# A change to a kernel

A Trainium2 kernel in Tile. Each change is traced through the code before it is run; then its result is given, and at the end why.

## The inputs

From the reference program:

~~~python
D_MODEL = 2048
BATCH = 1
SEQ = 256
DEPTH = 1
ATT_HEADS = 16
ATT_KV_HEADS = 2
HEAD_DIM = 64
ATT_WIDTH = ATT_HEADS * HEAD_DIM
KV_WIDTH = ATT_KV_HEADS * HEAD_DIM
GROUP = ATT_HEADS // ATT_KV_HEADS
WINDOW = 128
BLOCK = 128
ROT_DIM = HEAD_DIM // 4
ROPE_THETA = 500000.0
HG_HEADS = 8
HG_EXPAND = 128
HG_HEAD_V = 128
HG_F_WIDTH = HG_HEADS * HG_EXPAND
HG_V_WIDTH = HG_HEADS * HG_HEAD_V
CHUNK = 64
N_LB = DEPTH + 1
FFN_HIDDEN = ((8 * D_MODEL // 3 + 255) // 256) * 256
N_MOD = 6
IN_COLS = ATT_WIDTH + 2 * KV_WIDTH + 2 * HG_F_WIDTH + 2 * HG_V_WIDTH + 2 * D_MODEL
EPS = 1e-6
DEPTH_2 = 2
N_MIXERS = 2
GRID_W = 64
N_META = 16
NORM_EPS = 1e-6
ATTN_HEADS = 16
ATTN_KV_HEADS = 8
ATTN_GROUP = ATTN_HEADS // ATTN_KV_HEADS
ATTN_HEAD_DIM = 128
ATTN_WIDTH = ATTN_HEADS * ATTN_HEAD_DIM
ATTN_KV_WIDTH = ATTN_KV_HEADS * ATTN_HEAD_DIM
ATTN_IN = 2 * ATTN_WIDTH + 2 * ATTN_KV_WIDTH
Q_BLOCK = 128
ROPE_THETA_2 = 10000.0
ROPE_AXIS_DIM = ATTN_HEAD_DIM // 2
GLA_HEADS = 4
def setup_inputs(seed=0):
    out = dict(first_inputs(seed))
    for name, value in second_inputs(seed + 1).items():
        if name != "x":
            out[name + "_2"] = value
    return out
def setup_inputs(seed=0):
    import zlib
    import numpy as np
    out = dict(_drawn_inputs(seed))
    spreads = {}
    factors = {'hg_lower_bounds': 2.785,
     'attn_q_norm_2': 8.0,
     'attn_k_norm_2': 8.0,
     'gla_o_norm_2': 26.086,
     'post_norm_2': 2.746}
    for name, (base, spread) in spreads.items():
        noise = np.random.default_rng([zlib.crc32(name.encode()), seed]).standard_normal(out[name].shape)
        drawn = base * np.exp(spread * noise) if base else spread * noise
        out[name] = __import__('jax').numpy.asarray(drawn.astype(out[name].dtype))
    for name, factor in factors.items():
        out[name] = (out[name] * factor).astype(out[name].dtype)
    return out
~~~

## The kernel

This version passes the check below. Parts that the changes do not touch are left out, as marked.

~~~python
from contextlib import ExitStack
import concourse.bass as bass
import concourse.tile as tile
from concourse import mybir
from concourse._compat import with_exitstack
F32 = mybir.dt.float32
F32R = mybir.dt.float32r
I32 = mybir.dt.int32
U8 = mybir.dt.uint8
AF = mybir.ActivationFunctionType
ALU = mybir.AluOpType
AX = mybir.AxisListType
PSUM = bass.MemoryType.PSUM
D = 2048
S = 256
META = 16
T2 = S + META
KT = D // 128
HID = 5632
FGROUPS = [16, 16, 12]
CW = 1024
KG = [2, 2, 2, 2, 2, 2, 4]
KP = [2, 2, 2, 2, 2, 2, 2]
G1 = 28
GF = 6
G2 = 6
TF = S + 2
QSTEP = 2.0
KEYS2 = "k0 v0 k1 k2 v1 k3 k4 v2 k5 k6 v3 k7"
ORDER2 = [(t[0], int(t[1])) for t in KEYS2.split()]
_q, _r = 0, [("v", n) for n in range(8) if ("v", n) not in ORDER2] + [
    ("g", n) for n in range(16)]
for _i in range(48 - len(ORDER2)):
    if _q < 16 and _i >= _q * QSTEP:
        ORDER2.append(("q", _q))
        _q += 1
    else:
        ORDER2.append(_r.pop(0))
SEQ3 = "w0 v0 w1 v1 w2 g0 v2 w3 g1 v3 g2 g3"
ORDER3 = [("l", 0, 0)]
for _t in SEQ3.split():
    for _w, _n in dict(w=(("q", 2), ("k", 2)), v=(("v", 4),), g=(("g", 4),))[_t[0]]:
        ORDER3 += [(_w, int(_t[1]), _i) for _i in range(_n)]
NSLOT = 22
NT1 = 12
NT2 = 5
NRAW = 5
NADA = 5
C1 = 21
HG0 = 5
RATE0 = 0.01
LAG = 2
MID = ()
NHOLD = 5
NSPLIT = 3
AHEAD = 4.0
AHEADA = 3.0
SLACK = 1.0
HOP = dict(pe=0.2, dve=0.1, act=0.3)
RATES = (0.7, 0.55, 0.85, 0.2)
FORCE = 2.0
_VCOLS = {}
_n = 0
for _name, _w in [("c", 16), ("bada", 96), ("gpm", 16), ("gqm", 16), ("gpf", 16), ("gqf", 16),
                  ("hglb", 16), ("hgn", 1), ("pre", 32), ("post", 32), ("qn", 1), ("kn", 1),
                  ("gkb", 16), ("gon", 4), ("sink", 16)]:
    _VCOLS[_name] = (_n, _w)
    _n += _w
NVEC = _n
_FCOLS = {}
_n = 0
for _name, _w in [("ident", 128), ("ones", 128), ("perm1", 128), ("cos2", T2),
# ... lines 73 to 75 left out
NFC = _n
NUC = 7 * 64 + 128 + 64
def _tile_chunks(ap, nk):
    kc = nk if nk <= 8 else nk // 2
    return [ap[:, k0 * 128:(k0 + kc) * 128] for k0 in range(0, nk, kc)]
def _mod_flow():
    flow, j0 = [], 0
    for g, p in zip(KG, KP):
        pe = [("pe", j0, p, i) for i in range(4 * p)]
        dve = [("dve", s, j, half) for j in range(j0 + p, j0 + g) for s in range(2)
               for half in range(2)]
        at = [((i + 1.0) / len(l), n, x) for n, l in enumerate((dve, pe))
              for i, x in enumerate(l)]
        flow.append([x for _, _, x in sorted(at)])
        j0 += g
    return flow
# ... lines 92 to 114 left out
class Clock:
    def __init__(self):
        self.t = dict(pe=0.0, dve=0.0, act=0.0, dma=0.0)
        self.uses = {}
        self.end = 0.0
        self.table = None
    @staticmethod
    def span(ap):
        dims = list(ap.ap)
        p, lo = divmod(ap.offset, dims[0][0] or 1 << 30)
        return (ap.tensor.name, lo, lo + sum((n - 1) * s for s, n in dims[1:]) + 1, p,
                p + dims[0][1])
    def issue(self, key, cost, outs, ins):
        t = self.t[key]
        spans = [(self.span(o), True) for o in outs] + [(self.span(i), False) for i in ins]
        for (name, lo, hi, p, q), write in spans:
            for l, h, w, k, end, a, b in self.uses.get(name, ()):
                if l < hi and lo < h and a < q and p < b and (w or write):
                    t = max(t, end + (HOP.get(k, 0.0) if k != key else 0.0))
        end = t + cost
# ... lines 135 to 138 left out
        for (name, lo, hi, p, q), write in spans:
            u = [e for e in self.uses.get(name, ())
                 if e[4] > old and not (e[2] == write and e[3] == key and lo <= e[0]
                                        and e[1] <= hi and p <= e[5] and e[6] <= q)]
            u.append((lo, hi, write, key, end, p, q))
            self.uses[name] = u
        self.end = max(self.end, end)
    def follow(self, tile, before):
        ends = [e[4] for e in self.uses.pop(before, ())]
        if ends:
            self.uses[tile] = [(0, 1 << 30, True, None, max(ends), 0, 128)]
TABLES = {AF.Sigmoid: ("sig",), AF.Tanh: ("sig", "exp"), AF.Exp: ("exp",), AF.Ln: ("ln",),
          AF.Sin: ("sin",), AF.Sqrt: ("sqrt",)}
class Timed:
    def __init__(self, engine, clock, key, cost):
        self.engine, self.clock, self.key, self.cost = engine, clock, key, cost
    def __getattr__(self, name):
        f = getattr(self.engine, name)
        def issue(*args, **kw):
# ... lines 158 to 166 left out
            if self.key == "act":
                sets = TABLES.get(kw.get("func"))
                if sets and self.clock.table not in sets:
                    self.clock.table = sets[0]
                    cost += 1.28
# ... lines 172 to 176 left out
def body(ctx, tc, a, out, dbg=None):
    nc = tc.nc
    ctx.enter_context(tc.manual_schedule())
    cst = ctx.enter_context(tc.tile_pool(name="cst", bufs=1))
    wraw = ctx.enter_context(tc.tile_pool(name="wraw", bufs=NRAW))
    whp = ctx.enter_context(tc.tile_pool(name="whp", bufs=NSPLIT))
    wlp = ctx.enter_context(tc.tile_pool(name="wlp", bufs=NSPLIT))
    sm = ctx.enter_context(tc.tile_pool(name="sm", bufs=4))
    slp = ctx.enter_context(tc.tile_pool(name="slp", bufs=NSLOT))
    t1p = ctx.enter_context(tc.tile_pool(name="t1p", bufs=NT1))
    t2p = ctx.enter_context(tc.tile_pool(name="t2p", bufs=NT2))
    ps = ctx.enter_context(tc.tile_pool(name="ps", bufs=8, space=PSUM))
    rings = {}
    def taken(pool, n, tile):
        r = rings.setdefault(pool, [])
        r.append(tile.tensor.name)
        if len(r) > n:
            clock.follow(r[-1], r[-1 - n])
        return tile
    def bank(name):
        return ps.tile([128, 512], F32, tag="b", name=name)
    def slot(name, dt=F32):
        return slp.tile([128, 4 * T2], dt, tag="s", name=name)
    def slot4(name, dt=F32):
        return slot(name, dt)[:, :4 * S].rearrange("p (a t) -> p a t", a=4)
    def tiles(name, n, T, dt=F32):
        sl = {}
        class Lazy:
            def __getitem__(self, i):
                if i // 4 not in sl:
                    sl[i // 4] = slot(f"{name}{i // 4}", dt)
                return sl[i // 4][:, (i % 4) * T:(i % 4 + 1) * T]
            def two(self, i):
                return sl[i // 4][:, (i % 4) * T:(i % 4 + 2) * T].rearrange(
                    "p (a t) -> p a t", a=2)
        return Lazy()
    def t1(name="t1", T=S):
        return t1p.tile([128, T2], F32, tag="t", name=name)[:, :T]
    def t2(name="t2", n=2, T=S):
        return t2p.tile([128, 2 * T2], F32, tag="t", name=name)[:, :n * T].rearrange(
            "p (a t) -> p a t", a=n)
    def small(name, n):
        return sm.tile([128, n], F32, tag=name, name=name)
    clock = Clock()
    TE = Timed(nc.tensor, clock, "pe", lambda n, kw: n / 2400.0 * (
        4.0 if "lhsT" in kw and kw["lhsT"].dtype == F32 else 1.0) + 0.0025 if n > 16 else 0.11)
    VE = Timed(nc.vector, clock, "dve", lambda n, kw: max(0.07 + n / 960.0, 0.13))
    SE = Timed(nc.scalar, clock, "act", lambda n, kw: 0.1 + n / 1200.0)
    SY = Timed(nc.sync, clock, "dma", lambda n, kw: n * 512 / 390e3)
# ... lines 226 to 229 left out
    def dump(name, ap):
        if dbg and name in dbg:
            SY.dma_start(out=dbg[name], in_=ap)
    vec = cst.tile([128, NVEC], F32, name="vec")
    fc = cst.tile([128, NFC], F32, name="fc")
    uc = cst.tile([128, NUC], U8, name="uc")
# ... lines 236 to 238 left out
    def load_x():
        t = slot("x")
        SY.dma_start(out=t, in_=a["xt"][len(x) // 4])
        xs.append(t)
        x.extend(t[:, i * T2:(i + 1) * T2] for i in range(4))
    for _ in range(4):
        load_x()
    def V(name, i=0, n=1):
        o, w = _VCOLS[name]
        return vec[:, o + i:o + i + n]
    def C(name, i=0, n=None):
        o, w = _FCOLS[name]
        n = w - i if n is None else n
        return fc[:, o + i:o + i + n]
    ident = C("ident")
    ones = C("ones")
    identr = cst.tile([128, 128], F32R, name="identr")
    maskr = cst.tile([128, 2 * 128], F32R, name="maskr")
    hh = [cst.tile([128, T2], F32R, name=f"hh{k}") for k in range(KT)]
    hl = [cst.tile([128, T2], F32R, name=f"hl{k}") for k in range(KT)]
    mod = cst.tile([128, 6 * KT], F32, name="mod")
    ada2 = cst.tile([128, 1], F32, name="ada2")
    gcol = cst.tile([128, 4, KT], F32, name="gcol")
    r2 = cst.tile([128, T2], F32, name="r2")
    eps1 = cst.tile([128, 1], F32, name="eps1")
    spare1 = cst.tile([128, 1], F32, name="spare1")
# ... lines 265 to 268 left out
    def raw_tile(name):
        return taken("raw", NRAW, wraw.tile([128, CW], F32, tag="raw", name=name))
    def dma_chunks(upto):
        while ptr["dma"] < min(upto, len(plan)):
            i = ptr["dma"]
            n = plan[i].shape[1]
            raws[i] = raw_tile("raw")
            SY.dma_start(out=raws[i][:, :n], in_=plan[i])
            ptr["dma"] += 1
    def split_hi(upto):
        while ptr["hi"] < min(upto, len(plan)):
            i = ptr["hi"]
            n = plan[i].shape[1]
            dma_chunks(i + 1)
            wh = taken("wh", NSPLIT, whp.tile([128, CW], F32R, tag="wh", name="wh"))
            SE.copy(wh[:, :n], raws[i][:, :n])
            splits[i] = [wh, None]
            ptr["hi"] += 1
    def split_lo(upto):
        while ptr["lo"] < min(upto, len(plan)):
            i = ptr["lo"]
            n = plan[i].shape[1]
            split_hi(i + 1)
            wl = taken("wl", NSPLIT, wlp.tile([128, CW], F32R, tag="wl", name="wl"))
            tt(out=wl[:, :n], in0=raws.pop(i)[:, :n], in1=splits[i][0][:, :n].bitcast(F32),
               op=ALU.subtract)
            splits[i][1] = wl
            ptr["lo"] += 1
    def next_chunk():
        i = ptr["use"]
        ptr["use"] += 1
        split_lo(i + 1)
        split_hi(i + NSPLIT)
        return splits.pop(i)
    def later_chunks():
        i = ptr["use"]
        split_lo(i + NSPLIT - 1)
        split_hi(i + NSPLIT)
        dma_chunks(i + NSPLIT + 1)
    def mm3(o, wh, wl, xh, xl, first, last, skip=False):
        kw = dict(skip_group_check=True) if skip else {}
        TE.matmul(o, lhsT=wh, rhs=xh, start=first, stop=False, **kw)
        TE.matmul(o, lhsT=wh, rhs=xl, start=False, stop=False, **kw)
        TE.matmul(o, lhsT=wl, rhs=xh, start=False, stop=last, **kw)
    bg = []
    st_ = dict(quota=0.0, rate=0.0)
    def spawn(gen, name=None):
        bg.append([name, gen, clock.end])
    def advance(item):
        clock.end = 0.0
        try:
            next(item[1])
        except StopIteration:
            bg.remove(item)
            return True
        item[2] = clock.end
        return clock.end > 0.0
    def bg_step(count=True):
        t = clock.t
        end = t["pe"]
        ready = lambda: t["dve"] < end + AHEAD and t["act"] < end + AHEADA
        for item in list(bg):
            if not ready():
# ... lines 332 to 336 left out
        st_["quota"] = min(st_["quota"] + st_["rate"], 4.0)
        if st_["quota"] >= 1.0 and (ready() or st_["quota"] >= FORCE):
            st_["quota"] -= 1.0
            later_step()
    done = set()
    def until(*keys):
        while any(k not in done for k in keys):
            yield 0.0
    held = dict(n=0, most=NHOLD)
    def acquire(n):
        while held["n"] + n > held["most"]:
            yield 0.0
        held["n"] += n
    def release(n):
        held["n"] -= n
    def settle(cond):
        slack = SLACK
        while not cond():
            moved = False
            for item in list(bg):
                if item[2] <= clock.t["pe"] + slack:
                    moved = advance(item) or moved
                    if cond():
                        return
            if not moved:
                slack += 1.0
                assert slack < 99.0, "work that waits for itself"
    def finish(*names):
        settle(lambda: not any(b[0] in names for b in bg))
    kept = [0, 0]
    needs = {}
    def keep(n, m=0):
        kept[0] += n
        kept[1] += m
    def fits(n, m=0):
        return kept[0] + n <= NT1 - 1 and kept[1] + m <= NT2
    def space(n):
        while not fits(n):
            yield 0.0
        keep(n)
    def room(evac, n):
        return evac not in needs or fits(*needs[evac](n))
    wave = dict(left=0, most=0)
    done.add("r2")
    def last_tiles(one):
        for n in range(KT - 1):
            one(n, False)
        ready_sqrt()
        finish("y")
        one(KT - 1, True)
    def run(nk, hi, lo, T, evac, n, last=False):
        wave["most"] -= 1
        settle(lambda: wave["left"] <= max(wave["most"], 0))
        acc = bank("acc")
        kc = nk if nk <= 8 else nk // 2
        for k0 in range(0, nk, kc):
            wh, wl = next_chunk()
            for kk in range(kc):
# ... lines 395 to 397 left out
                if kk in MID:
                    bg_step(False)
            if last and k0 + kc == nk:
                return evac(n, acc[:, :T])
            later_chunks()
            if k0 + kc == nk:
                settle(lambda: "r2" in done and room(evac, n))
                clock.end = 0.0
                evac(n, acc[:, :T])
            bg_step()
    def newton(v, r, t):
        stt(out=t, in0=r, scalar=-0.5, in1=v, op0=ALU.mult, op1=ALU.mult)
        tt(out=t, in0=t, in1=r, op=ALU.mult)
        stt(out=r, in0=t, scalar=1.5, in1=r, op0=ALU.add, op1=ALU.mult)
    def rsqrt(v, r, t):
        ts(out=t.bitcast(I32), in0=v.bitcast(I32), scalar1=1, scalar2=None,
           op0=ALU.arith_shift_right)
        ts(out=r.bitcast(I32), in0=t.bitcast(I32), scalar1=-1, scalar2=0x5F3759DF,
           op0=ALU.mult, op1=ALU.add)
        for _ in range(3):
            newton(v, r, t)
    def blocks(T):
        return [(o, min(128, T - o)) for o in range(0, T, 128)]
    def mean_eps(v, src, T, w, width):
        nf = T // 128 * w
        ts(out=v[:, :nf], in0=src[:, :nf], scalar1=1.0 / width, scalar2=1e-6, op0=ALU.mult,
           op1=ALU.add)
        m = T % 128
        if m:
            ts(out=v[:m, nf:nf + w], in0=src[:m, nf:nf + w], scalar1=1.0 / width, scalar2=1e-6,
               op0=ALU.mult, op1=ALU.add)
    def row_sums(st, sq, T, first, last):
        for i, (o, m) in enumerate(blocks(T)):
            TE.matmul(st[:m, i:i + 1], lhsT=sq[:, o:o + m], rhs=ones[:, 0:1],
                             start=(first and i == 0), stop=last, skip_group_check=True)
    def ready_sqrt():
        act(out=spare1, in_=eps1, func=AF.Sqrt)
    def rstd_rows(st, T, width, root=True):
        bl = blocks(T)
        n, m = len(bl), T % 128
        v, r, w = small("rv", 4), small("rr", 4), small("rw", 4)
        parts = [(128, slice(0, T // 128))] + ([(m, slice(n - 1, n))] if m else [])
# ... lines 440 to 458 left out
    def rstd_sums(accs, T, width, root=True):
        st = bank("st")
        for i, acc in enumerate(accs):
            row_sums(st, acc, T, i == 0, i == len(accs) - 1)
        return rstd_rows(st, T, width, root)
    def now(gen):
        while True:
            try:
                next(gen)
            except StopIteration as e:
                return e.value
    def head_sums(qt, i, nh, sq, T):
        for b, (o, m) in enumerate(blocks(T)):
            c = b * nh + i
            TE.matmul(qt[:m, c:c + 1], lhsT=sq[:, o:o + m], rhs=ones[:, 0:1], start=True,
                      stop=True)
    def rstd_tokens(qt, nh, T):
        n = len(blocks(T)) * nh
        v, r, w = small("hv", 24), small("hr", 24), small("hw", 24)
        if T % 128:
            VE.memset(v[:, :n], 1.0)
        mean_eps(v, qt, T, nh, 128)
        rsqrt(v[:, :n], r[:, :n], w[:, :n])
        return r
    def by_heads(r, nh, T):
        bk = bank("rbk")
        for i, (o, m) in enumerate(blocks(T)):
            TE.transpose(bk[:nh, o:o + m], r[:m, i * nh:(i + 1) * nh], ident[:m, :m])
        c = t1("rc", T)[:nh]
        SE.copy(c, bk[:nh, :T])
        return c
    def pair(hi, lo, t, scale=None):
        if scale is None:
            SE.copy(hi, t)
        else:
            SE.mul(hi, t, scale)
        yield 0.0
        pair_lo(hi, lo, t, scale)
        yield 0.34
    def pair_lo(hi, lo, t, scale=None):
        if scale is None:
            tt(out=lo, in0=t, in1=hi.bitcast(F32), op=ALU.subtract)
        else:
            stt(out=lo, in0=t, scalar=scale, in1=hi.bitcast(F32), op0=ALU.mult, op1=ALU.subtract)
    ada_raw = []
    ada_todo = []
    def modv(s, j, n=1):
        return mod[:, s * KT + j:s * KT + j + n]
    def ada_load():
        if ada_todo and len(ada_raw) < NADA:
            raw = slot("araw")[:, :CW]
            SY.dma_start(out=raw, in_=a["w_mod"][ptr["mod"]])
            ptr["mod"] += 1
            ada_raw.append((ada_todo.pop(0), raw))
    units = {}
    def ada_use():
        piece, raw = ada_raw.pop(0)
        if piece[0] == "dve":
            later_piece(*piece[1:], raw)
            return None
        _, j0, g, i = piece
        if i == 0:
            units[j0] = bank("ada")
        w, nq, kn = (128, 2, 4) if g == 1 else (g * 64, 4, 4 // g)
        for kk in range(kn):
            k = i * kn + kk
            for q in range(nq):
                TE.matmul(units[j0][32 * q:32 * q + 32, :w],
                          lhsT=V("c", k).to_broadcast([128, 32]),
                          rhs=raw[:, (kk * nq + q) * w:(kk * nq + q + 1) * w],
                          start=(k == 0), stop=(k == KT - 1), skip_group_check=True)
        return ada_columns(j0, g) if i == 4 * g - 1 else None
    def ada_columns(j0, g):
        w, n = (128, 64) if g == 1 else (g * 64, 128)
# ... lines 533 to 550 left out
    def later_load():
        if later_todo:
            s, j, half = later_todo.pop(0)
            raw = raw_tile("araw")
            SY.dma_start(out=raw, in_=a["w_adat"][(s - 2) * KT + j, :,
                                                       half * CW:(half + 1) * CW])
            later_raw.append((s, j, half, raw))
    def later_use():
        later_piece(*later_raw.pop(0))
    def later_piece(s, j, half, raw):
        m = modv(s, j)
        stt(out=raw, in0=raw, scalar=1.0, in1=cb[half], op0=ALU.mult, op1=ALU.mult,
            accum_out=ada2[:, half:half + 1] if half == 0 else m)
        if half == 0:
            return
        stt(out=m, in0=m, scalar=ada2[:, 0:1], in1=V("bada", s * KT + j), op0=ALU.add,
            op1=ALU.add)
        g = {1: (0, "gpm", 1.0), 2: (1, "gqm", 0.0), 4: (2, "gpf", 1.0), 5: (3, "gqf", 0.0)}.get(s)
        if g is not None:
            stt(out=gcol[:, g[0], j:j + 1], in0=m, scalar=g[2], in1=V(g[1], j), op0=ALU.add,
                op1=ALU.mult)
    def c_rows():
        cb.extend(slot("cb")[:, :CW] for _ in range(2))
        for i in range(2):
            SY.dma_start(out=cb[i], in_=a["c"][i * CW:(i + 1) * CW].partition_broadcast(128))
    def later_sets(*sets):
        later_todo.extend((s, j, h) for s in sets for j in range(KT) for h in range(2))
    def later_step():
        cost = 0.0
        if later_raw:
            later_use()
            cost = 1.3
        later_load()
        return cost
    def later_finish():
        while later_todo or later_raw:
            later_step()
    def shift_columns():
        for j in range(KT):
            SE.copy(hh[j][:, S:TF], modv(3, j).to_broadcast([128, 2]))
        yield 0.0
        for j in range(KT):
            tt(out=hl[j][:, S:TF], in0=modv(3, j).to_broadcast([128, 2]),
               in1=hh[j][:, S:TF].bitcast(F32), op=ALU.subtract)
            if j % 4 == 3:
                yield 0.3
    R = slice(META, T2)
    P = [slot4(f"P{g}") for g in range(2)]
# ... lines 599 to 602 left out
    def to_tokens(t, dst, key=None):
        vt = bank("vt")
        for b in range(2):
            TE.transpose(vt[:, b * 128:(b + 1) * 128], t[:, b * 128:(b + 1) * 128], ident)
        SE.copy(dst, vt[:, :256].rearrange("p (b d) -> p b d", b=2))
        done.add(key)
        yield 0.0
    def first_place(n):
        if n >= 24:
            n -= 24
            return pair_of(qr, n), aq_pair(n)
        kind, g = ((0, 0), (0, 1), (1, 0), (2, 0), (1, 1), (2, 1))[n // 4]
        i = n % 4
        t = (P, qh, ih)[kind][g][:, i:i + 2]
        return t, (f_pair, q_pair, i_pair)[kind](g, i, t)
    def pair_of(tl, n):
        tl[n]
        return tl.two(n)
    def f_pair(g, i, t):
        yield 0.0
        act(out=t, in_=t, func=AF.Sigmoid)
        done.add(("f", g, i))
        yield 0.0
    def q_pair(g, i, t):
        yield 0.0
        th = t2("th")
        act(out=th, in_=t, func=AF.Tanh, scale=0.5)
        yield 0.0
        stt(out=t, in0=th, scalar=1.0, in1=t, op0=ALU.add, op1=ALU.mult)
        done.add(("q", g, i))
        yield 0.6
    def i_pair(g, i, t):
        yield 0.0
        if i == 0:
            vtok[g] = slot(f"vtok{g}")[:, :1024].rearrange("p (h b d) -> p h b d", h=4, b=2)
        yield from to_tokens(t[:, 0], vtok[g][:, i], None)
        yield from to_tokens(t[:, 1], vtok[g][:, i + 1], ("i", g, i))
    def aq_pair(n):
        yield 0.0
        yield from rope1(n, qr[n], qr[n])
        yield from rope1(n + 1, qr[n + 1], qr[n + 1])
    hgn2 = cst.tile([128, 1], F32, name="hgn2")
    gon2 = cst.tile([128, 4], F32, name="gon2")
    hpi = cst.tile([128, 1], F32, name="hpi")
    lbt = cst.tile([128, 5, 8], F32, name="lbt")
    def later_constants():
        for i in range(0, NUC, 256):
            n = min(256, NUC - i)
            t = t1("mask")
            nc.scalar.dma_start(out=t[:, :n], in_=a["uc"][:, i:i + n])
            nc.gpsimd.tensor_copy(uc[:, i:i + n], t[:, :n])
        t = t1("mask")
        nc.scalar.dma_start(out=t, in_=a["amask"])
        SE.copy(maskr, t)
        SE.copy(identr, ident)
        ts(out=hgn2, in0=V("hgn"), scalar1=0.5, scalar2=None, op0=ALU.mult)
        ts(out=gon2, in0=V("gon", 0, 4), scalar1=0.5, scalar2=None, op0=ALU.mult)
        VE.memset(hpi, 1.5707963267948966)
        a0, a1 = V("hglb", 0, 8), V("hglb", 8, 8)
        tt(out=lbt[:, 0], in0=a0, in1=a1, op=ALU.max)
        tt(out=lbt[:, 1], in0=a0, in1=lbt[:, 0], op=ALU.subtract)
        tt(out=lbt[:, 2], in0=a1, in1=lbt[:, 0], op=ALU.subtract)
        act(out=lbt[:, 1:3], in_=lbt[:, 1:3], func=AF.Exp)
        tt(out=lbt[:, 3], in0=lbt[:, 1], in1=lbt[:, 2], op=ALU.add)
        VE.reciprocal(out=lbt[:, 3], in_=lbt[:, 3])
        tt(out=lbt[:, 3], in0=lbt[:, 3], in1=lbt[:, 1], op=ALU.mult)
        ts(out=lbt[:, 4], in0=lbt[:, 3], scalar1=-1.0, scalar2=1.0, op0=ALU.mult, op1=ALU.add)
    akv = slot4("akv")
    kr, vat, cos1, sin1 = (akv[:, i] for i in range(4))
    def angles():
        ang, trn = t1("ang"), t1("trn")
        posi = t1("posi").bitcast(I32)
        nc.scalar.dma_start(out=posi, in_=a["pos"].partition_broadcast(128))
        yield 0.0
        VE.tensor_copy(ang, posi)
        ts(out=ang, in0=ang, scalar1=C("invf"), scalar2=None, op0=ALU.mult)
        ts(out=trn, in0=ang, scalar1=0.15915494309189535, scalar2=12582912.0, op0=ALU.mult,
           op1=ALU.add)
        ts(out=trn, in0=trn, scalar1=12582912.0, scalar2=None, op0=ALU.subtract)
        yield 0.8
        for part in (6.25, 0.033203125, -1.7817820413520692e-05):
            stt(out=ang, in0=trn, scalar=-part, in1=ang, op0=ALU.mult, op1=ALU.add)
        ts(out=ang, in0=ang, scalar1=3.1415925, scalar2=-3.1415925, op0=ALU.min, op1=ALU.max)
        stt(out=trn, in0=ang, scalar=-1.0, in1=ang, op0=ALU.mult, op1=ALU.max)
        yield 1.6
        act(out=sin1, in_=ang, func=AF.Sin)
        act(out=cos1, in_=trn, func=AF.Sin, scale=-1.0, bias=hpi)
        done.add("angles")
        yield 0.0
    H1 = (lambda k: hh[k][:, :S]), (lambda k: hl[k][:, :S])
    def win(evac, n):
        run(KT, H1[0], H1[1], S, evac, n)
    ohh, ohl = tiles("ohh", 8, S, F32R), tiles("ohl", 8, S, F32R)
    oah, oal = tiles("oah", 8, S, F32R), tiles("oal", 8, S, F32R)
    def hgrn(g):
        if g:
            yield from until(("hgrn", g - 1))
        yield from until(*[(kind, g, i) for kind in "fqi" for i in (0, 2)])
        yield from acquire(2)
        Pg, q = P[g], qh[g]
        for i in range(4):
            n = g * 4 + i
            ts(out=Pg[:, i], in0=Pg[:, i], scalar1=lbt[:, 4, n:n + 1], scalar2=lbt[:, 3, n:n + 1],
               op0=ALU.mult, op1=ALU.add)
        key = slot4("key")
        S0 = slot("S0")[:, :1024].rearrange("p (h b t) -> p h b t", h=4, b=2)
        nc.gpsimd.memset(S0, 0.0)
        yield 0.8
        act(out=key, in_=Pg, func=AF.Copy, scale=-1.0, bias=1.0)
        act(out=Pg, in_=Pg, func=AF.Ln)
        dump(f"logf{g}", Pg)
        yield 0.0
        S8 = S0.rearrange("p h b t -> p (h b) t")
        def own_scores():
            out_ = []
            for pr in range(2):
                sb = bank("hgs")
                for i in range(4):
                    hd, b = pr * 2 + i // 2, i % 2
                    sl = slice(b * 128, (b + 1) * 128)
                    TE.matmul(sb[:, i * 128:(i + 1) * 128], lhsT=key[:, hd, sl],
                                     rhs=q[:, hd, sl], start=True, stop=True)
                out_.append(sb)
            return out_
        def put_own(banks):
            m = uc[:, 448:576].unsqueeze(1).to_broadcast([128, 4, 128])
            for pr, sb in enumerate(banks):
                VE.copy_predicated(S8[:, pr * 4:pr * 4 + 4], m,
                                          sb.rearrange("p (a t) -> p a t", a=4))
        def scores(R, h):
            sb = bank("hgs")
            for hd in range(4):
                for b in range(2):
                    t = R[:, hd, b * 128:(b + 1) * 128]
                    i = hd * 2 + b
                    TE.matmul(
                        sb[:, i * 64:(i + 1) * 64].rearrange("p (n h) -> p n h", h=h), lhsT=t,
                        rhs=t.rearrange("p (n two h) -> p n two h", two=2, h=h)[:, :, 1, :],
                        start=True, stop=True)
            return sb
        def put(lev, sb):
            h = 1 << lev
            n = 64 // h
            m = uc[:, lev * 64:(lev + 1) * 64].rearrange("p (n h) -> p n h", h=h)
            VE.copy_predicated(
                S8.rearrange("p a (n two h) -> p a n two h", two=2, h=h)[:, :, :, 1, :],
                m.unsqueeze(1).to_broadcast([128, 8, n, h]),
                sb.rearrange("p (a n h) -> p a n h", a=8, h=h))
# ... lines 751 to 784 left out
        SX = key.rearrange("p a t -> p (a t)")[:, :512].rearrange("p (h t) -> p h t", h=4)
# ... lines 786 to 818 left out
        ohs[g] = o_
        done.add(("hgrn", g))
    ohs = {}
    def hg_gate(hd, t):
        while hd // 4 not in ohs:
            yield 0.0
        stt(out=t, in0=t, scalar=1.0, in1=ohs[hd // 4][:, hd % 4], op0=ALU.add, op1=ALU.mult)
        yield 0.34
        yield from pair(ohh[hd], ohl[hd], t, hgn2)
    def rope1(n, t, dst):
        yield from until("angles")
        pq = bank("pq")
        TE.matmul(pq[:, :S], lhsT=C("perm1"), rhs=t, start=True, stop=True)
        u = t1()
        tt(out=u, in0=pq[:, :S], in1=sin1, op=ALU.mult)
        tt(out=t, in0=t, in1=cos1, op=ALU.mult)
        tt(out=dst, in0=t, in1=u, op=ALU.add)
        done.add(("rope", n))
        yield 1.0
    def evac_rope1(n, p):
        t = t1()
        SE.copy(t, p)
        spawn(rope1(n, t, qr[n] if n < 8 else kr), "rope")
    def evac_av(n, p):
        t = t1()
        SE.copy(t, p)
        spawn(to_tokens(t, vat.rearrange("p (b d) -> p b d", b=2), "vat"), "rope")
    att = dict(live=0, done=0)
    def two(name, tb):
        if tb:
            return t2(name, 2, 256)
        return t1(name).rearrange("p (a t) -> p a t", a=2)
    def attend1(g, jq):
        yield from until("vat", ("rope", 8), ("rope", 2 * jq), ("rope", 2 * jq + 1))
        while att["live"] >= 2:
            yield 0.0
# ... lines 855 to 924 left out
        att["live"] -= 1
        att["done"] += 1
        yield 0.7
    def evac_gh(n, p):
        t = t1("gh")
        act(out=t, in_=p, func=AF.Tanh, scale=0.5)
        spawn(hg_gate(n, t), "hg")
    st = bank("st")
    for k in range(KT):
        sq = t1()
        act(out=sq, in_=x[k][:, R], func=AF.Square)
        TE.matmul(st[:, :S], lhsT=ones, rhs=sq, start=(k == 0), stop=(k == KT - 1))
    rbs, v, w = t1("rbs"), t1("rv"), t1("rw")
    ts(out=v, in0=st[:, :S], scalar1=1.0 / D, scalar2=1e-6, op0=ALU.mult, op1=ALU.add)
    rsqrt(v, rbs, w)
    flow = _mod_flow()
    ada_todo += [x for f in flow for x in f]
    def first_h(k):
        hf = hfs[k] = t1("hf")
        stt(out=hf, in0=x[k][:, R], scalar=gcol[:, 0, k:k + 1], in1=rbs, op0=ALU.mult,
            op1=ALU.mult)
        act(out=hh[k][:, :S], in_=hf, func=AF.Identity, bias=modv(0, k))
    def first_lo(k):
        stt(out=hl[k][:, :S], in0=hfs.pop(k), scalar=modv(0, k), in1=hh[k][:, :S].bitcast(F32),
            op0=ALU.add, op1=ALU.subtract)
    hfs = {}
    n0 = len(flow[0])
    for _ in range(n0):
        ada_load()
    dma_chunks(1)
    for i in range(n0):
        u = ada_use()
        if i >= 2:
            ada_load()
        if i == n0 - 2:
            dma_chunks(3)
    next(u)
    split_lo(1)
    now(u)
    for _ in range(4):
        ada_load()
    dma_chunks(4)
    for k in range(KG[0]):
        first_h(k)
    for k in range(KG[0]):
        first_lo(k)
    ends = [G1 * sum(KG[:i + 1]) // 8 - LAG for i in range(len(KG) - 1)]
    due = [(e, sum(len(f) for f in flow[:i + 2])) for i, e in enumerate(ends)]
    used, want, at, fins = n0, float(n0), 0, []
    k0 = 0
    for gi, g in enumerate(KG):
        m = 8 // g
        nch = G1 // m
        last = gi == len(KG) - 1
        for c in range(nch):
            wh, wl = next_chunk()
            banks = []
            for i in range(m):
# ... lines 983 to 985 left out
                for kk in range(g):
                    ks = slice((i * g + kk) * 128, (i * g + kk + 1) * 128)
                    mm3(o, wh[:, ks], wl[:, ks], hh[k0 + kk][:, :S], hl[k0 + kk][:, :S],
                        kk == 0 and i % 2 == 0, kk == g - 1, skip=True)
            if c == nch - LAG and not last:
                for f in fins:
                    now(f)
                del fins[:]
                for k in range(k0 + g, k0 + g + KG[gi + 1]):
                    first_h(k)
            if c == nch - 1 and not last:
                for k in range(k0 + g, k0 + g + KG[gi + 1]):
                    first_lo(k)
            later_chunks()
            for i, p in enumerate(banks):
# ... lines 1001 to 1003 left out
                    SE.copy(dst, p)
                else:
                    tt(out=dst, in0=p, in1=dst, op=ALU.add)
                if last:
                    spawn(then, "first")
            at += 1
            want += max([(n - want) / (e - at + 1.0) for e, n in due if e >= at], default=0.0)
            while used < int(want + 1e-6):
                u = ada_use()
                ada_load()
                used += 1
                if u:
                    fins.append(u)
                    next(u)
            if at == 1:
                c_rows()
                ada_load()
                ada_load()
            if last and c == 0:
                later_sets(2, 4, 3)
                st_["rate"] = RATE0
            if last and c == nch - HG0:
                spawn(hgrn(0), "hg")
            if at == C1:
                later_constants()
            if at == C1 + 1:
                spawn(angles(), "ang")
            if at > C1:
                bg_step()
        k0 += g
    st_["rate"] = RATES[0]
    spawn(hgrn(1), "hg")
    for n in range(G1 - 24, 9):
        win(evac_rope1, n)
    win(evac_av, 0)
    for g in range(2):
        for jq in range(4):
            spawn(attend1(g, jq), "att")
    gat = tiles("gat", 2 * KT, S)
    def evac_gate(n, p):
        act(out=gat[n], in_=p, func=AF.Tanh, scale=0.5)
    def proj(n):
        y2 = []
        for oph, opl in ((oah, oal), (ohh, ohl)):
            wh, wl = next_chunk()
            yb = bank("yp")
            for k in range(8):
                ks = slice(k * 128, (k + 1) * 128)
                mm3(yb[:, :S], wh[:, ks], wl[:, ks], oph[k], opl[k], k == 0, k == 7)
            y2.append(yb[:, :S])
            later_chunks()
            if len(y2) == 1:
                ta = t1()
                stt(out=ta, in0=gat[2 * n], scalar=1.0, in1=y2[0], op0=ALU.add, op1=ALU.mult)
                bg_step()
            else:
                tb = t1()
                stt(out=tb, in0=gat[2 * n + 1], scalar=1.0, in1=y2[1], op0=ALU.add, op1=ALU.mult)
                tt(out=ta, in0=ta, in1=tb, op=ALU.add)
                spawn(pair(H1[0](n), H1[1](n), ta, 0.5), "pair")
                bg_step()
    for n in range(28):
        if n == 12:
            settle(lambda: 0 in ohs)
        if n == 20:
            settle(lambda: att["done"] == 8)
        win(evac_gate, n)
    for n in range(8):
        settle(lambda: len(ohs) == 2)
        win(evac_gh, n)
    for n in range(28, 32):
# ... lines 1075 to 1083 left out
    def add_sq(acc, sq):
        if acc.tensor.name not in done:
            done.add(acc.tensor.name)
            VE.tensor_copy(acc, sq)
        else:
            tt(out=acc, in0=acc, in1=sq, op=ALU.add)
        yield 0.34
    def evac_y(y, accs, T, col):
        def evac(n, p):
            sq = accs[1] if n == KT - 1 else t1("sq", T)
            act(out=sq, in_=p, func=AF.Square)
            SE.mul(y[n], p, col(n))
            if n < KT - 1:
                spawn(add_sq(accs[0], sq), "y")
        return evac
    def residual(rb, y, T, col, k):
        t0 = T2 - T
        t = t1("u", T)
        tt(out=t, in0=rb[:, :T], in1=y[k], op=ALU.mult)
        if col is None:
            tt(out=x[k][:, t0:], in0=t, in1=x[k][:, t0:], op=ALU.add)
        else:
            stt(out=x[k][:, t0:], in0=t, scalar=col(k), in1=x[k][:, t0:], op0=ALU.mult,
                op1=ALU.add)
    def next_layer(y, yacc, Ty, ycol, Tx, xcol, G, T, evac):
# ... lines 1109 to 1113 left out
        def begin(k):
            if k >= KT:
                return
            residual(rb, y, Ty, ycol, k)
            if k:
                SE.mul(hh[k][:, :Tx], x[k][:, t0:], xcol(k))
            else:
                ts(out=hh[k][:, :Tx], in0=x[k][:, t0:], scalar1=xcol(k), scalar2=None,
                   op0=ALU.mult)
                begin_lo(k)
            sqs[k] = t1("sq", Tx)
            act(out=sqs[k], in_=x[k][:, t0:], func=AF.Square)
        def begin_lo(k):
            if k < KT:
                pair_lo(hh[k][:, :Tx], hl[k][:, :Tx], x[k][:, t0:], xcol(k))
# ... lines 1129 to 1131 left out
        for k in range(KT):
# ... lines 1133 to 1135 left out
            if k == 0:
                for w, v in ((wh, h), (wl, h), (wh, l)):
                    for o, ks in tiles_:
                        TE.matmul(o, lhsT=w[:, ks], rhs=v, start=w is wh and v is h, stop=False)
            else:
                for o, ks in tiles_:
# ... lines 1142 to 1147 left out
        def norm():
# ... lines 1149 to 1153 left out
            SE.copy(r2[:, :Tx], rx[:, :Tx])
            done.add("r2")
            yield 0.0
            for g in range(G):
# ... lines 1158 to 1161 left out
                yield 0.0
        done.remove("r2")
        wave.update(left=G, most=G + 1)
        spawn(norm(), "norm")
    finish("pair")
    st_["rate"] = RATES[2]
    y, yacc = tiles("y", KT, S), [t1("yacc"), t1("yacc")]
    def out_tile(n, last):
        if n in (2, 5, 8, 11):
            load_x()
        run(KT, H1[0], H1[1], S, evac_y(y, yacc, S, lambda n: gcol[:, 1, n:n + 1]), n, last)
        if n == KT - 5:
            later_finish()
            spawn(shift_columns(), "y")
    last_tiles(out_tile)
    ffc = cst.tile([128, 88], F32, name="ffc")
    ffs = {}
    zz = {}
    def evac_ff(n, p):
        j, up = n // 2, n % 2
        cc = ffc[:, n:n + 1]
        VE.tensor_copy(cc, p[:, S:S + 1])
        t = t1("t")
        tt(out=t, in0=p[:, :S], in1=r2[:, :S], op=ALU.mult)
        spawn(ff_up(j, t, cc, zz["h"], zz["l"]) if up else ff_gate(j, t, cc), "ff")
        return 0.45
    def ff_gate(j, t, cc):
        m = t1("m")
        act(out=m, in_=t, func=AF.Sigmoid, bias=cc)
        yield 0.0
        stt(out=m, in0=t, scalar=cc, in1=m, op0=ALU.add, op1=ALU.mult)
        ffs[j] = m
        yield 0.34
    def ff_up(j, t, cc, zh, zl):
        while j not in ffs:
            yield 0.0
        stt(out=t, in0=t, scalar=cc, in1=ffs.pop(j), op0=ALU.add, op1=ALU.mult)
        yield 0.34
        yield from pair(zh[j], zl[j], t)
    H2 = (lambda k: hh[k][:, :TF]), (lambda k: hl[k][:, :TF])
    y2, yacc2 = tiles("y", KT, S), [t1("yacc"), t1("yacc")]
    def evac_part(gi):
        def evac(n, p):
            if gi == 0:
                SE.copy(y2[n], p)
            else:
                tt(out=y2[n], in0=p, in1=y2[n], op=ALU.add)
            if gi == len(FGROUPS) - 1:
                if n == KT - 1:
                    tt(out=yacc2[1], in0=y2[n], in1=y2[n], op=ALU.mult)
                else:
                    spawn(y2_sq(n), "y")
            return 0.34 * min(gi, 1)
        return evac
    def y2_sq(n):
        sq = t1("sq")
        act(out=sq, in_=y2[n], func=AF.Square)
        yield 0.0
        yield from add_sq(yacc2[0], sq)
    for gi, gn in enumerate(FGROUPS):
        zz["h"], zz["l"] = tiles("zh", gn, S, F32R), tiles("zl", gn, S, F32R)
        n0 = 0
        if gi == 0:
            next_layer(y, yacc, S, None, S, lambda k: gcol[:, 2, k:k + 1], GF, TF, evac_ff)
            dump("x1", x[5])
            later_sets(5)
            st_["rate"] = RATES[3]
            n0 = GF
        for n in range(n0, 2 * gn):
            run(KT, H2[0], H2[1], TF, evac_ff, n)
        finish("ff")
        zh, zl = zz["h"], zz["l"]
        if gi == len(FGROUPS) - 1:
            later_finish()
        def part_tile(n, last):
            run(gn, lambda k: zh[k], lambda k: zl[k], S, evac_part(gi), n, last)
        if gi < len(FGROUPS) - 1:
            for n in range(KT):
                part_tile(n, False)
        else:
            last_tiles(part_tile)
    T = T2
    tbs = blocks(T)
    HA = (lambda k: hh[k]), (lambda k: hl[k])
# ... lines 1246 to 1250 left out
    def scaled(name, p, r=slice(0, T2)):
        t = t1(name, p.shape[1])
        tt(out=t, in0=p, in1=r2[:, r], op=ALU.mult)
        return t
    def turned(t, u):
        for i in range(4):
            o, s = 32 * i, 32 * (i ^ 1)
            SY.dma_start(out=u[o:o + 32], in_=t[s:s + 32])
    def rope2(t, u, dst):
        tt(out=u, in0=u, in1=C("sin2"), op=ALU.mult)
        tt(out=t, in0=t, in1=C("cos2"), op=ALU.mult)
        tt(out=dst, in0=t, in1=u, op=ALU.add)
    def ready_head(p, norm):
        t = scaled("rt", p)
        sq = t1("sq", T)
        act(out=sq, in_=t, func=AF.Square)
        SE.mul(t, t, norm)
        u = t1("ru", T)
        turned(t, u)
        return t, sq, u
    def key_head(n, t, sq, u):
# ... lines 1272 to 1279 left out
        keep(-3)
        done.add(("key", n))
        yield 1.05
        if n < 7:
            return
        yield from until(*[("key", i) for i in range(8)])
        r = rstd_tokens(ssb["k"], 8, T)
        release(1)
# ... lines 1288 to 1290 left out
        for i in range(8):
# ... lines 1292 to 1294 left out
            tt(out=kk2[i], in0=rb[:, :T], in1=kk2[i], op=ALU.mult)
            done.add(("kk2", i))
            yield 0.35
    def evac_k2(n, p):
        spawn(key_head(n, *ready_head(p, V("kn"))), "kv")
    def value_head(n, t):
        vt = bank("vt")
        for b, (o, m) in enumerate(tbs):
            TE.transpose(vt[:m, b * 128:(b + 1) * 128], t[:, o:o + m], ident)
        for b, (o, m) in enumerate(tbs):
            SE.copy(vt2[b][:m, n, :], vt[:m, b * 128:(b + 1) * 128])
        keep(-1)
        done.add(("v2", n))
        yield 0.0
    def evac_v2(n, p):
        spawn(value_head(n, scaled("rt", p)), "kv")
    pbs = blocks(2 * T)
    pairs2 = {}
    def query_pair(j, t, sq, u):
# ... lines 1314 to 1328 left out
        yield 0.0
        yield from until(("kk2", j))
        yield from space(5)
        mx = small("mx2", 20).rearrange("p (c b) -> p c b", c=4)
        pts = []
        for bs in ((0, 1, 2), (3, 4)):
            yield from acquire(len(bs))
            scs = {}
            for b in bs:
# ... lines 1338 to 1348 left out
            for b in bs:
# ... lines 1350 to 1353 left out
                pts.append(p)
            release(len(bs))
            yield 0.0
        keep(0, -1)
# ... lines 1358 to 1392 left out
    def evac_q2(n, p):
        j, i = divmod(n, 2)
        if i == 0:
            pairs2[j] = [t2(c, 2, T) for c in ("qp", "qs", "qu")]
        t, sq, u = pairs2[j]
        tt(out=t[:, i], in0=p, in1=r2, op=ALU.mult)
        act(out=sq[:, i], in_=t[:, i], func=AF.Square)
        SE.mul(t[:, i], t[:, i], V("qn"))
        turned(t[:, i], u[:, i])
        if i:
            spawn(query_pair(j, *pairs2.pop(j)), "at")
    oph, opl = tiles("oph", 16, T, F32R), tiles("opl", 16, T, F32R)
    def evac_g2(n, p):
        g = scaled("g", p)
        t = t1("gt", T)
        act(out=t, in_=g, func=AF.Tanh, scale=0.5)
        spawn(gate_head(n, g, t), "gate")
        return 0.35
    def gate_head(n, g, t):
        yield 0.0
        stt(out=t, in0=t, scalar=1.0, in1=g, op0=ALU.add, op1=ALU.mult)
        keep(-1)
        yield 0.35
        while n not in oo:
            yield 0.0
        tt(out=t, in0=t, in1=oo.pop(n), op=ALU.mult)
        yield 0.35
        yield from pair(oph[n], opl[n], t, 0.5)
        keep(-1)
# ... lines 1422 to 1425 left out
    def evac_seq(i, p):
        f, n = seq[i]
        a, b = need[f](n)
        keep(a, min(b, 3))
        return f(n, p)
# ... lines 1431 to 1440 left out
    HR = (lambda k: hh[k][:, R]), (lambda k: hl[k][:, R])
# ... lines 1442 to 1448 left out
    def gla_gates(hd):
        if hd:
            yield from until(("gates", hd - 1))
        N = slot("N").rearrange("p (a t) -> p a t", a=4)
        E = slot("E").rearrange("p (a t) -> p a t", a=4)
# ... lines 1454 to 1473 left out
    def gla_scores(hd):
        while hd not in Ns:
            yield 0.0
        N = Ns.pop(hd)
# ... lines 1478 to 1524 left out
        for h in (64, 128):
# ... lines 1526 to 1532 left out
            LU = slot("LU")[:, :1024].rearrange("p (a t) -> p a t", a=8)
            L, U = LU[:, 0:4], LU[:, 4:8]
# ... lines 1535 to 1574 left out
        SS = slot("SS")[:, :3 * S].rearrange("p (a t) -> p a t", a=3)
# ... lines 1576 to 1630 left out
    def evac_lr(_, p):
        tt(out=lr, in0=p, in1=r2, op=ALU.mult)
        for hd in range(4):
            spawn(gla_gates(hd), "gates")
        return 0.35
# ... lines 1636 to 1650 left out
    def evac_gv(i, p):
        hd, n = divmod(i, 4)
        spawn(gla_value(hd, n, scaled("vt", p)), f"go{hd}")
        if n == 3:
            spawn(gla_out(hd), f"go{hd}")
        return 0.35
    def evac_go(n, p):
        spawn(gla_gate(n, scaled("g", p, R)), "gate")
        return 0.35
    def gla_gate(n, g):
        t = t1("gt")
        act(out=t, in_=g, func=AF.Tanh, scale=0.5)
        yield 0.0
        stt(out=t, in0=t, scalar=1.0, in1=g, op0=ALU.add, op1=ALU.mult)
        yield 0.34
        while n // 4 not in gouts:
            yield 0.0
        tt(out=t, in0=t, in1=gouts[n // 4][:, n % 4], op=ALU.mult)
        yield 0.34
        yield from pair(gph[n], gpl[n], t, gon2[:, n % 4:n % 4 + 1])
# ... lines 1671 to 1684 left out
    def x_pair(k):
        return xs[k // 4][:, k % 4 * T2:(k % 4 + 2) * T2].rearrange(
            "p (a t) -> p a t", a=2)[:, :, R]
# ... lines 1688 to 1690 left out
    def sum_x(k):
        sums[k] = bank("sum").rearrange("p (a t) -> p a t", a=2)
        TE.matmul(sums[k], lhsT=ident, rhs=x_pair(k), start=True, stop=False)
# ... lines 1694 to 1712 left out
def _pack(np, w, cols):
    K = w.shape[0]
    kt = K // 128
    v = w.reshape(kt, 128, w.shape[1])
    out = np.zeros((len(cols), 128, kt, 128), w.dtype)
    for i, c in enumerate(cols):
        for dst, src, n in c:
            out[i, :, :, dst:dst + n] = v[:, :, src:src + n].transpose(1, 0, 2)
    return out.reshape(len(cols), 128, kt * 128)
def _wave(np, w, cols):
    kt, g = w.shape[0] // 128, len(cols)
    return _pack(np, w, cols).reshape(g, 128, kt, 128).transpose(2, 1, 0, 3).reshape(
        kt, 128, g * 128)
def _full(start, n):
    return [[(0, start + i * 128, 128)] for i in range(n)]
# ... lines 1728 to 1836 left out
def kernel(**inputs):
# ... lines 1838 to 1843 left out
    aps = {n: nc.dram_tensor(f"in_{n}", v.shape, _mybir.dt.from_np(v.dtype),
                             kind="ExternalInput").ap() for n, v in arrays.items()}
    out = nc.dram_tensor("out_t", (D, S), F32, kind="ExternalOutput").ap()
# ... lines 1847 to 1851 left out
~~~

## The check

Each version is built for the chip and then run in the instruction-level simulator with its race detector on. The run must end, and the outputs must be finite and agree with the reference within bounds. A version can fail by a data race, a semaphore race, a deadlock, NaN or inf, wrong values, a read of memory that it has not written, or a refusal by the build. The simulator fills memory that was never written with NaN and refuses most reads of bytes that still belong to an earlier tile. Tile gives a tile its slot at its first write; tiles of one tag take their slots in the order in which the code first writes them, while other ready work may be reordered; a deadlock over slots is found when the kernel is built.

## Change 1, to the kernel above

~~~diff
--- before.py
+++ after.py
@@ -20,7 +20,7 @@
 FGROUPS = [16, 16, 12]
 CW = 1024
 KG = [2, 2, 2, 2, 2, 2, 4]
-KP = [2, 2, 2, 2, 2, 2, 2]
+KP = [2, 2, 2, 2, 2, 2, 4]
 G1 = 28
 GF = 6
 G2 = 6
@@ -45,7 +45,7 @@
 NT1 = 12
 NT2 = 5
 NRAW = 5
-NADA = 5
+NADA = 4
 C1 = 21
 HG0 = 5
 RATE0 = 0.01
@@ -504,8 +504,8 @@
     ada_todo = []
     def modv(s, j, n=1):
         return mod[:, s * KT + j:s * KT + j + n]
-    def ada_load():
-        if ada_todo and len(ada_raw) < NADA:
+    def ada_load(most=NADA):
+        if ada_todo and len(ada_raw) < most:
             raw = slot("araw")[:, :CW]
             SY.dma_start(out=raw, in_=a["w_mod"][ptr["mod"]])
             ptr["mod"] += 1
@@ -653,6 +653,8 @@
             nc.gpsimd.tensor_copy(uc[:, i:i + n], t[:, :n])
         t = t1("mask")
         nc.scalar.dma_start(out=t, in_=a["amask"])
+        for _ in range(6):
+            yield 0.0
         SE.copy(maskr, t)
         SE.copy(identr, ident)
         ts(out=hgn2, in0=V("hgn"), scalar1=0.5, scalar2=None, op0=ALU.mult)
@@ -667,9 +669,12 @@
         VE.reciprocal(out=lbt[:, 3], in_=lbt[:, 3])
         tt(out=lbt[:, 3], in0=lbt[:, 3], in1=lbt[:, 1], op=ALU.mult)
         ts(out=lbt[:, 4], in0=lbt[:, 3], scalar1=-1.0, scalar2=1.0, op0=ALU.mult, op1=ALU.add)
+        done.add("constants")
+        yield 0.0
     akv = slot4("akv")
     kr, vat, cos1, sin1 = (akv[:, i] for i in range(4))
     def angles():
+        yield from until("constants")
         ang, trn = t1("ang"), t1("trn")
         posi = t1("posi").bitcast(I32)
         nc.scalar.dma_start(out=posi, in_=a["pos"].partition_broadcast(128))
@@ -697,7 +702,7 @@
     def hgrn(g):
         if g:
             yield from until(("hgrn", g - 1))
-        yield from until(*[(kind, g, i) for kind in "fqi" for i in (0, 2)])
+        yield from until("constants", *[(kind, g, i) for kind in "fqi" for i in (0, 2)])
         yield from acquire(2)
         Pg, q = P[g], qh[g]
         for i in range(4):
@@ -950,7 +955,7 @@
     hfs = {}
     n0 = len(flow[0])
     for _ in range(n0):
-        ada_load()
+        ada_load(n0)
     dma_chunks(1)
     for i in range(n0):
         u = ada_use()
@@ -1025,7 +1030,7 @@
             if last and c == nch - HG0:
                 spawn(hgrn(0), "hg")
             if at == C1:
-                later_constants()
+                spawn(later_constants(), "ang")
             if at == C1 + 1:
                 spawn(angles(), "ang")
             if at > C1:
~~~

### Trace

1. The diff, hunk by hunk.
   - `KP` last entry goes 2 to 4. This touches the last modulation group (j0 = 12, g = 4): its pieces, its "ada" PSUM bank, and the columns of `mod` and `gcol`.
   - `NADA` goes 5 to 4. This is the number of "araw" slots loaded ahead (pool `slp`, tag "s", 22 slots).
   - `ada_load` gains `most=NADA`.
   - `later_constants` gets six bare yields between the `amask` load and `SE.copy(maskr, t)`. It becomes a generator holding one `t1p` tile.
   - `later_constants` ends with `done.add("constants")`; `angles` waits on that key.
   - `hgrn` waits on the same key.
   - The start-up loads call `ada_load(n0)`.
   - `later_constants()` is now spawned under "ang" when `at == C1`.

2. The pieces of the last group.
   - In `_mod_flow`, `pe = [("pe", j0, p, i) for i in range(4 * p)]` gives 16 pieces for p = 4, and the dve list runs over `range(16, 16)`, so it is empty.
   - Before, there were 8 pe pieces and 2·2·2 = 8 dve pieces. Both are 16, so the flow lengths stay 8, 8, 8, 8, 8, 8, 16, total 64.
   - `due`, `want` and the number of `w_mod` loads are therefore unchanged.

3. The matmuls of the widened unit.
   - In `ada_use`, g = 4 gives `w, nq, kn` = 256, 4, 1. Piece i covers k = i, so i = 0..15 covers k = 0..15.
   - The moving slice ends at (0·4+3+1)·256 = 1024 = `CW`, inside the raw tile.
   - The output is `units[12][32q:32q+32, :256]`, 1024 bytes per partition in a 2 KiB bank.
   - `start=(k == 0)` is issued once per q, each in its own 32-partition quadrant. The Trainium skill's PSUM page says that on trn2 a first matmul clears bits over the bank by the quadrants written, so the four starts do not erase one another.
   - Piece 15 satisfies `i == 4 * g - 1` and returns `ada_columns(12, 4)`. The four quadrants hold 4·256 = 1024 columns, which is 4 columns j × 2 sets × 128.

4. Do those columns reach `mod` and `gcol` before `first_h(12..15)`?
   - The last `due` entry is e = 28·12//8 − 2 = 40 with n = 64. When `at` is 40, `want` gains (64 − want)/1, so all 64 pieces are used.
   - The unit is appended to `fins` and stepped once. In the next trip, c = 5 of group 5, `for f in fins: now(f)` finishes it before `first_h`. That closes the order.
   - The body of `ada_columns` is partly left out. Its printed line `w, n = (128, 64) if g == 1 else (g * 64, 128)` takes g as a parameter and gives 256 here, which would fit a `t1` tile of 272 columns. The host packing is left out too.

5. The start-up loads.
   - n0 = 8. `ada_load(n0)` runs eight times with `len(ada_raw)` 0..7, so all eight load. Before, five loaded.
   - Slots: 4 for x plus 8 for araw is 12 of 22. `P`, `qh` and the others get no slot until their first write.
   - In the use loop the lengths after `ada_use` are 7, 6, 5, 4, 3, 3, 3, 3. The default `most` of 4 refuses at i = 2 and 3 and loads at i = 4..7, leaving 4.
   - The next four `ada_load()` calls do nothing. Could `ada_raw.pop(0)` later find an empty list? Each main-loop `ada_use` is followed by `ada_load`, so the list returns to 4 until `ada_todo` is empty, and `used` ends at 64. No pop from empty.
   - `ada_todo.pop(0)` and `ptr["mod"] += 1` move together, so piece and data stay paired. Steady-state slot use falls by one.

6. Is `cb` still written in time?
   - `c_rows()` still runs at `at == 1`. The modulation flow now has no dve pieces, and `later_piece` reads `cb` for sets 2, 4, 3 and 5 long after that. The two `ada_load()` calls there are no-ops at length 4.

7. `later_constants` as a generator.
   - At `at == 21` it is spawned; `bg_step` runs only for `at > C1`. At 22 `angles` is spawned behind it and stepping begins. Part of `bg_step` is left out.
   - The first advance issues three `uc` blocks (256, 256, 128 = 640 = `NUC`) and the `amask` load. Six idle yields follow, then everything else, then the key.
   - The only printed call was the replaced one, so no plain call is left that would create an unused generator.

8. Who reads the deferred bytes, and could a read be issued before the write?
   - `lbt` and `uc`: `hgrn` does `yield from until("constants", ...)` before its `ts` on `lbt` and before `put`. `hgrn(1)` also waits for `("hgrn", 0)`.
   - `hpi`: `angles` waits on the key before the `AF.Sin` with `bias=hpi`.
   - `hgn2`: `hg_gate` loops until `ohs` holds its group, which `hgrn` sets.
   - `maskr` and `identr`: no printed line reads them. `attend1` starts with `until("vat", ("rope", 8), ...)`, `rope1` starts with `until("angles")`, and `angles` follows "constants", so reads inside attention are covered. `ada_columns` ran before C1 in the old order as well, so it cannot have depended on `identr` from this routine.
   - `gon2` is read only in the last mixer.
   - Once a write precedes a read in program order, Tile's tracked dependencies order the engines.

9. Can the held `mask` tile or the new waits deadlock?
   - The `amask` tile keeps one of 12 `t1p` slots over six idle steps. From `at` 22 the printed t1 users are `hf`, 2 tiles per group (4 for the last), freed by `first_lo`. `angles` takes its three only after the key. That is well below 12.
   - Key cycle: "constants" depends on no key, `angles` on "constants", `rope1` on "angles", `hgrn` on "constants" and the first-wave keys. It is acyclic.
   - In `evac_rope1`, five tiles (n = 4..8) and then one for `evac_av` could be pending while `angles` needs three: 9 of 12 even if stepping is slow.

10. Can idle yields trip the assert in `settle`?
   - An idle advance sets `clock.end` to 0 and returns False. The first advance does too, because its `nc.scalar` and `nc.gpsimd` calls are untimed. Each fruitless pass adds 1.0 to `slack`.
   - About seven such passes bring `slack` to about 8, against `assert slack < 99.0`. Also, from `at` 22 to 56 some thirty `bg_step` calls come before the waves.

11. Weighing. No printed line shows a fault. The counts stay at 64 pieces, the slots reach 12 of 22 at start-up, and every read of a deferred constant before the last mixer sits behind a key. The riskiest new access is the four-column unit: its matmuls close with `w, nq, kn` = 256, 4, 1 and its deadline with `now(f)`, but the unpacking and the host layout are only partly visible. The riskiest moved reads, of `lbt` and `uc`, are closed by `until("constants", ...)`. The forecast is a pass, with the remaining doubt on the unseen unpacking giving wrong values.

Verdict before the run: it passes the check (chance of passing: 87 in 100).

### Result

The version passed the check.

## Why change 1 passed

A near version read memory that it had not written, or went out of bounds:

~~~text
RuntimeError: Attempt to read data for sbuf tensor hpi_146 (id: 61) accessed memory that's uninitialized
~~~

From that version to this one:

~~~diff
--- before.py
+++ after.py
@@ -670,7 +670,10 @@
         tt(out=lbt[:, 3], in0=lbt[:, 3], in1=lbt[:, 1], op=ALU.mult)
         ts(out=lbt[:, 4], in0=lbt[:, 3], scalar1=-1.0, scalar2=1.0, op0=ALU.mult, op1=ALU.add)
+        done.add("constants")
+        yield 0.0
     akv = slot4("akv")
     kr, vat, cos1, sin1 = (akv[:, i] for i in range(4))
     def angles():
+        yield from until("constants")
         ang, trn = t1("ang"), t1("trn")
         posi = t1("posi").bitcast(I32)
@@ -700,5 +703,5 @@
         if g:
             yield from until(("hgrn", g - 1))
-        yield from until(*[(kind, g, i) for kind in "fqi" for i in (0, 2)])
+        yield from until("constants", *[(kind, g, i) for kind in "fqi" for i in (0, 2)])
         yield from acquire(2)
         Pg, q = P[g], qh[g]
~~~

The decisive risk is losing an order that the plain call gave. In the kernel before the change, `later_constants()` ran to its end at `at == C1`, one trip before `spawn(angles(), "ang")`. As a generator, it gives up control six times before `VE.memset(hpi, 1.5707963267948966)`.

`angles` has three yields before `act(out=cos1, in_=trn, func=AF.Sin, scale=-1.0, bias=hpi)`. Without a wait it reaches that read on its fourth advance, while the memset comes on the seventh advance of `later_constants`. The near version's message, uninitialized `hpi_146`, fits that count; the exact stepping in `bg_step` is left out.

The passing version adds `done.add("constants")` after the last constant and `yield from until("constants")` at the head of `angles`, so the memset is issued before the read. Tile then orders the two engines from the tracked access. It cannot supply a write that comes only later in program order.

The wait in `hgrn` guards `lbt` and `uc` in the same way. The message does not name them, and a version lacking only that wait is not shown.

The deciding rule, a write before the first read, comes from the check and the message.

On a chip. No chip run of this version is shown, and a pass in the simulator leaves that open.

The trace in hindsight. The forecast was right. Step 8 decided it: it names `hpi` and closes it with the key in `angles`, which the near version's message confirms.

Step 9 is false at "the printed t1 users are `hf`": `rbs` is also a `t1` tile and `first_h` still reads it. With `rbs`, the mask and up to four `hf` tiles the count is 6 of 12, so the conclusion stands.

Step 4 left the unpacking in `ada_columns` and the host layout open; step 8 inferred part of the order for `identr`, and step 7 noted that `bg_step` is partly left out. The pass settles, for this check, the doubt about the widened unit's values.

To carry over. When straight-line set-up code becomes a generator that yields before some of its writes, list every tile it writes and find, for each reader, the wait that keeps the read behind the write; count the yields on both sides where there is none.
